# Sample-side attention scores, MoBA and cross: rows regrouped by head across the PSUM quadrants, with the matching query, probability and output layouts

A Trainium2 kernel in raw Bass, reviewed for correctness before it was run.

## The reference

~~~python
import functools
import jax, jax.numpy as jnp
from jax import lax
import numpy as np
D_MODEL = 1024
BATCH = 1
SEQ = 512
DEPTH = 1
DEC_BATCH = 8
DEC_SEQ = 4
PAST_LEN = 512
PAGE_SIZE = 128
MIX_WIDTH = D_MODEL
HG_HEADS = 4
HG_DIM = (MIX_WIDTH // 2) // HG_HEADS
HG_WIDTH = HG_HEADS * HG_DIM
HG_CHUNK = 32
MB_HEADS = 8
MB_DIM = (MIX_WIDTH - HG_WIDTH) // MB_HEADS
MB_WIDTH = MB_HEADS * MB_DIM
MB_BLOCK = 256
MB_TOPK = 3
MB_QBLK = 64
IN_WIDTHS = (HG_WIDTH, HG_WIDTH, HG_WIDTH, HG_WIDTH, MB_WIDTH, MB_WIDTH, MB_WIDTH)
IN_PROJ = sum(IN_WIDTHS)
MEM_LEN = 256
XA_HEADS = 4
XA_DIM = D_MODEL // XA_HEADS
N_GROUPS = 4
EXP_PER_GROUP = 8
N_EXPERTS = N_GROUPS * EXP_PER_GROUP
EXP_TOPK = 2
D_EXPERT = D_MODEL
MOE_BLK = 128
RMS_EPS = 1e-6
kernel_name = 'hymba_hgrn2_moba_hmoe_step'
def _rmsnorm(x, g):
    xf = x.astype(jnp.float32)
    y = xf * lax.rsqrt(jnp.mean(xf * xf, axis=-1, keepdims=True) + RMS_EPS)
    return (y * g.astype(jnp.float32)).astype(x.dtype)
def _alibi_slopes(n):
    return np.power(2.0, -8.0 * np.arange(1, n + 1) / n).astype(np.float32)
def _hgrn2_chunked(q, k, logf, v, s0):
    B, T, H, K = q.shape
    c = min(HG_CHUNK, T)
    n = -(-T // c)
    pad = n * c - T
    def prep(a):
        a = jnp.pad(a.astype(jnp.float32), ((0, 0), (0, pad), (0, 0), (0, 0)))
        return jnp.moveaxis(a.reshape(B, n, c, H, a.shape[-1]), 1, 0)
    tri = jnp.tril(jnp.ones((c, c), bool))[None, :, :, None, None]
    def step(S, blk):
        qc, kc, lc, vc = blk
        b = jnp.cumsum(lc, axis=1)
        decay = jnp.exp(jnp.where(tri, b[:, :, None] - b[:, None, :], -jnp.inf))
        att = jnp.einsum('bthk,bshk,btshk->bhts', qc, kc, decay)
        o = (jnp.einsum('bhts,bshv->bthv', att, vc)
             + jnp.einsum('bthk,bhkv->bthv', qc * jnp.exp(b), S))
        bl = b[:, -1]
        S = (jnp.exp(bl)[..., None] * S
             + jnp.einsum('bshk,bshv->bhkv', kc * jnp.exp(bl[:, None] - b), vc))
        return S, o
    S, o = lax.scan(step, s0.astype(jnp.float32), (prep(q), prep(k), prep(logf), prep(v)))
    o = jnp.moveaxis(o, 0, 1).reshape(B, n * c, H, v.shape[-1])[:, :T]
    return o, S
def _moba_seq(q, k, v, p0):
    T = q.shape[0]
    L = k.shape[0]
    nb = -(-L // MB_BLOCK)
    padk = nb * MB_BLOCK - L
    kb = jnp.pad(k, ((0, padk), (0, 0), (0, 0))).astype(jnp.float32).reshape(nb, MB_BLOCK, MB_HEADS, MB_DIM)
    vb = jnp.pad(v, ((0, padk), (0, 0), (0, 0))).astype(jnp.float32).reshape(nb, MB_BLOCK, MB_HEADS, MB_DIM)
    kb_h = jnp.moveaxis(kb, 2, 0)
    vb_h = jnp.moveaxis(vb, 2, 0)
    kmean = jnp.mean(kb, axis=1)
    kk = max(1, min(MB_TOPK, nb - 1))
    qb = min(MB_QBLK, T)
    nq = -(-T // qb)
    padq = nq * qb - T
    qp = jnp.pad(q.astype(jnp.float32), ((0, padq), (0, 0), (0, 0))).reshape(nq, qb, MB_HEADS, MB_DIM)
    pos = (p0 + jnp.minimum(jnp.arange(nq * qb), T - 1)).reshape(nq, qb)
    slopes = jnp.asarray(_alibi_slopes(MB_HEADS))
    heads = jnp.arange(MB_HEADS)[:, None, None]
    offs = jnp.arange(MB_BLOCK)
    blk_ids = jnp.arange(nb)
    scale = MB_DIM ** -0.5
    def qstep(args):
        qq, pp = args
        blk = pp // MB_BLOCK
        gate = jnp.einsum('qhd,nhd->hqn', qq, kmean)
        gate = jnp.where(blk_ids[None, None, :] < blk[None, :, None], gate, -jnp.inf)
        _, sel = lax.top_k(gate, kk)
        valid = sel < blk[None, :, None]
        ksel = kb_h[heads, sel]
        vsel = vb_h[heads, sel]
        dist_sel = (pp[None, :, None, None] - (sel[..., None] * MB_BLOCK + offs)).astype(jnp.float32)
        s_sel = jnp.einsum('qhd,hqjsd->hqjs', qq, ksel) * scale - slopes[:, None, None, None] * dist_sel
        s_sel = jnp.where(valid[..., None], s_sel, -jnp.inf).reshape(MB_HEADS, qb, kk * MB_BLOCK)
        kown = kb[blk]
        vown = vb[blk]
        kpos = blk[:, None] * MB_BLOCK + offs
        dist_own = (pp[:, None] - kpos).astype(jnp.float32)
        s_own = jnp.einsum('qhd,qshd->hqs', qq, kown) * scale - slopes[:, None, None] * dist_own[None]
        s_own = jnp.where((kpos <= pp[:, None])[None], s_own, -jnp.inf)
        p = jax.nn.softmax(jnp.concatenate([s_sel, s_own], axis=-1), axis=-1)
        o = (jnp.einsum('hqs,hqsd->qhd', p[..., :kk * MB_BLOCK],
                        vsel.reshape(MB_HEADS, qb, kk * MB_BLOCK, MB_DIM))
             + jnp.einsum('hqs,qshd->qhd', p[..., kk * MB_BLOCK:], vown))
        return o
    o = lax.map(qstep, (qp, pos))
    return o.reshape(nq * qb, MB_HEADS, MB_DIM)[:T].astype(q.dtype)
def _moba_prompt(q, k, v):
    return lax.map(lambda a: _moba_seq(a[0], a[1], a[2], 0), (q, k, v))
def _moba_sample(q, k, v, pool_k, pool_v, page_table):
    def one(a):
        qb, kn, vn, pt = a
        kp = pool_k[pt].reshape(-1, MB_HEADS, MB_DIM)
        vp = pool_v[pt].reshape(-1, MB_HEADS, MB_DIM)
        kf = jnp.concatenate([kp, kn.astype(kp.dtype)], axis=0)
        vf = jnp.concatenate([vp, vn.astype(vp.dtype)], axis=0)
        return _moba_seq(qb, kf, vf, kp.shape[0])
    return lax.map(one, (q, k, v, page_table))
def _mem_kv(mem, g_mem, w_xk, w_xv):
    B, M, _ = mem.shape
    m = _rmsnorm(mem, g_mem)
    return ((m @ w_xk).reshape(B, M, XA_HEADS, XA_DIM), (m @ w_xv).reshape(B, M, XA_HEADS, XA_DIM))
def _cross_attn(h, mk, mv, w_xq, w_xo):
    B, T, _ = h.shape
    q = (h @ w_xq).reshape(B, T, XA_HEADS, XA_DIM)
    s = jnp.einsum('bthd,bmhd->bhtm', q.astype(jnp.float32), mk.astype(jnp.float32)) * XA_DIM ** -0.5
    p = jax.nn.softmax(s, axis=-1)
    o = jnp.einsum('bhtm,bmhd->bthd', p, mv.astype(jnp.float32)).astype(h.dtype)
    return o.reshape(B, T, D_MODEL) @ w_xo
def _grouped_experts(x, eid, gates, w1, w3, w2):
    n, d = x.shape
    a = n * EXP_TOPK
    flat_e = eid.reshape(-1)
    flat_t = jnp.arange(a) // EXP_TOPK
    flat_g = gates.reshape(-1).astype(jnp.float32)
    order = jnp.argsort(flat_e)
    se = flat_e[order]
    counts = jnp.bincount(flat_e, length=N_EXPERTS)
    padc = ((counts + MOE_BLK - 1) // MOE_BLK) * MOE_BLK
    start = jnp.cumsum(counts) - counts
    pend = jnp.cumsum(padc)
    pstart = pend - padc
    dest = pstart[se] + jnp.arange(a) - start[se]
    rows = -(-(a + N_EXPERTS * (MOE_BLK - 1)) // MOE_BLK) * MOE_BLK
    nblk = rows // MOE_BLK
    row_tok = jnp.full((rows,), n, jnp.int32).at[dest].set(flat_t[order].astype(jnp.int32))
    row_g = jnp.zeros((rows,), jnp.float32).at[dest].set(flat_g[order])
    blk_e = jnp.minimum(jnp.searchsorted(pend, jnp.arange(nblk) * MOE_BLK, side='right'), N_EXPERTS - 1)
    xs = jnp.concatenate([x, jnp.zeros((1, d), x.dtype)], axis=0)[row_tok].reshape(nblk, MOE_BLK, d)
    def expert(args):
        xb, e = args
        hmid = jax.nn.silu(xb @ w1[e]) * (xb @ w3[e])
        return hmid @ w2[e]
    outs = lax.map(expert, (xs, blk_e)).reshape(rows, d).astype(jnp.float32)
    y = jnp.zeros((n + 1, d), jnp.float32).at[row_tok].add(outs * row_g[:, None])[:n]
    return y.astype(x.dtype)
def _hmoe(h, w_grp, b_grp, w_exp, b_exp, w1, w3, w2):
    B, T, D = h.shape
    x = h.reshape(B * T, D)
    n = x.shape[0]
    glog = (x @ w_grp).astype(jnp.float32) + b_grp.astype(jnp.float32)
    gw, gsel = lax.top_k(jax.nn.softmax(glog, axis=-1), 1)
    gw, gsel = gw[:, 0], gsel[:, 0]
    elog = ((x @ w_exp).astype(jnp.float32) + b_exp.astype(jnp.float32)).reshape(n, N_GROUPS, EXP_PER_GROUP)
    eprob = jax.nn.softmax(elog[jnp.arange(n), gsel], axis=-1)
    ew, esel = lax.top_k(eprob, EXP_TOPK)
    gates = gw[:, None] * ew / jnp.sum(ew, axis=-1, keepdims=True)
    eid = gsel[:, None] * EXP_PER_GROUP + esel
    return _grouped_experts(x, eid, gates, w1, w3, w2).reshape(B, T, D)
def _layer(x, s0, moba_fn, mem_k, mem_v, g_mix, w_in, lb, hg_norm, w_out, g_cross, w_xq, w_xo,
           g_ffn, w_grp, b_grp, w_exp, b_exp, w1, w3, w2):
    B, T, _ = x.shape
    h = _rmsnorm(x, g_mix)
    proj = h @ w_in
    offs = np.cumsum((0,) + IN_WIDTHS)
    hq, hf, hi, hg, mq, mk, mv = [proj[..., int(offs[j]):int(offs[j + 1])] for j in range(len(IN_WIDTHS))]
    q = jax.nn.silu(hq).reshape(B, T, HG_HEADS, HG_DIM)
    f = lb + (1.0 - lb) * jax.nn.sigmoid(hf.astype(jnp.float32))
    logf = jnp.log(f).reshape(B, T, HG_HEADS, HG_DIM)
    kh = (1.0 - f).reshape(B, T, HG_HEADS, HG_DIM)
    o, s_new = _hgrn2_chunked(q, kh, logf, hi.reshape(B, T, HG_HEADS, HG_DIM), s0)
    o = _rmsnorm(o, hg_norm) * jax.nn.silu(hg.reshape(B, T, HG_HEADS, HG_DIM).astype(jnp.float32))
    mk4 = mk.reshape(B, T, MB_HEADS, MB_DIM)
    mv4 = mv.reshape(B, T, MB_HEADS, MB_DIM)
    att = moba_fn(mq.reshape(B, T, MB_HEADS, MB_DIM), mk4, mv4)
    mix = jnp.concatenate([o.reshape(B, T, HG_WIDTH).astype(x.dtype),
                           att.reshape(B, T, MB_WIDTH).astype(x.dtype)], axis=-1) @ w_out
    x = x + mix
    x = x + _cross_attn(_rmsnorm(x, g_cross), mem_k, mem_v, w_xq, w_xo)
    x = x + _hmoe(_rmsnorm(x, g_ffn), w_grp, b_grp, w_exp, b_exp, w1, w3, w2)
    return x, s_new, mk4, mv4
def setup_inputs(seed: int = 0) -> dict:
    key = jax.random.key(seed)
    ks = jax.random.split(key, 32)
    f32 = jnp.float32
    n_pages = PAST_LEN // PAGE_SIZE
    used = DEC_BATCH * n_pages
    n_phys = used + max(1, used // 4)
    def nrm(i, shape, scale=1.0):
        return jax.random.normal(ks[i], shape, f32) * scale
    def gain(i, shape):
        return 1.0 + 0.02 * jax.random.normal(ks[i], shape, f32)
    page_table = jax.random.permutation(ks[7], n_phys)[:used].reshape(DEC_BATCH, n_pages).astype(jnp.int32)
    return {
        'x_prompt': nrm(0, (BATCH, SEQ, D_MODEL)),
        'x_sample': nrm(1, (DEC_BATCH, DEC_SEQ, D_MODEL)),
        'state_hgrn': nrm(2, (DEPTH, DEC_BATCH, HG_HEADS, HG_DIM, HG_DIM), 0.5),
        'cache_moba_k': nrm(3, (DEPTH, n_phys, PAGE_SIZE, MB_HEADS, MB_DIM)),
        'cache_moba_v': nrm(4, (DEPTH, n_phys, PAGE_SIZE, MB_HEADS, MB_DIM)),
        'cache_mem_k': nrm(5, (DEPTH, DEC_BATCH, MEM_LEN, XA_HEADS, XA_DIM)),
        'cache_mem_v': nrm(6, (DEPTH, DEC_BATCH, MEM_LEN, XA_HEADS, XA_DIM)),
        'page_table': page_table,
        'mem_prompt': nrm(8, (BATCH, MEM_LEN, D_MODEL)),
        'g_mix': gain(9, (DEPTH, D_MODEL)),
        'w_in': nrm(10, (DEPTH, D_MODEL, IN_PROJ), D_MODEL ** -0.5),
        'hg_lb': nrm(11, (DEPTH + 1, HG_WIDTH), 0.5),
        'hg_norm': gain(12, (DEPTH, HG_DIM)),
        'w_out': nrm(13, (DEPTH, MIX_WIDTH, D_MODEL), MIX_WIDTH ** -0.5),
        'g_cross': gain(14, (DEPTH, D_MODEL)),
        'g_mem': gain(15, (DEPTH, D_MODEL)),
        'w_xq': nrm(16, (DEPTH, D_MODEL, D_MODEL), D_MODEL ** -0.5),
        'w_xk': nrm(17, (DEPTH, D_MODEL, D_MODEL), D_MODEL ** -0.5),
        'w_xv': nrm(18, (DEPTH, D_MODEL, D_MODEL), D_MODEL ** -0.5),
        'w_xo': nrm(19, (DEPTH, D_MODEL, D_MODEL), D_MODEL ** -0.5),
        'g_ffn': gain(20, (DEPTH, D_MODEL)),
        'w_grp': nrm(21, (DEPTH, D_MODEL, N_GROUPS), D_MODEL ** -0.5),
        'b_grp': nrm(22, (DEPTH, N_GROUPS), 0.01),
        'w_exp': nrm(23, (DEPTH, D_MODEL, N_EXPERTS), D_MODEL ** -0.5),
        'b_exp': nrm(24, (DEPTH, N_EXPERTS), 0.01),
        'w1': nrm(25, (DEPTH, N_EXPERTS, D_MODEL, D_EXPERT), D_MODEL ** -0.5),
        'w3': nrm(26, (DEPTH, N_EXPERTS, D_MODEL, D_EXPERT), D_MODEL ** -0.5),
        'w2': nrm(27, (DEPTH, N_EXPERTS, D_EXPERT, D_MODEL), D_EXPERT ** -0.5),
        'g_final': gain(28, (D_MODEL,)),
    }
def reference(x_prompt, x_sample, state_hgrn, cache_moba_k, cache_moba_v, cache_mem_k, cache_mem_v,
              page_table, mem_prompt, g_mix, w_in, hg_lb, hg_norm, w_out, g_cross, g_mem, w_xq, w_xk,
              w_xv, w_xo, g_ffn, w_grp, b_grp, w_exp, b_exp, w1, w3, w2, g_final):
    lbs = jnp.cumsum(jax.nn.softmax(hg_lb.astype(jnp.float32), axis=0), axis=0)
    xp, xs = x_prompt, x_sample
    sp_l, kp_l, vp_l, mk_l, mv_l, ss_l, ks_l, vs_l = [], [], [], [], [], [], [], []
    for l in range(DEPTH):
        lw = (g_mix[l], w_in[l], lbs[l], hg_norm[l], w_out[l], g_cross[l], w_xq[l], w_xo[l], g_ffn[l],
              w_grp[l], b_grp[l], w_exp[l], b_exp[l], w1[l], w3[l], w2[l])
        mkp, mvp = _mem_kv(mem_prompt, g_mem[l], w_xk[l], w_xv[l])
        s0 = jnp.zeros((xp.shape[0], HG_HEADS, HG_DIM, HG_DIM), jnp.float32)
        xp, sp, kp, vp = _layer(xp, s0, _moba_prompt, mkp, mvp, *lw)
        moba_s = functools.partial(_moba_sample, pool_k=cache_moba_k[l], pool_v=cache_moba_v[l],
                                   page_table=page_table)
        xs, ss, ks_, vs_ = _layer(xs, state_hgrn[l], moba_s, cache_mem_k[l], cache_mem_v[l], *lw)
        sp_l.append(sp); kp_l.append(kp); vp_l.append(vp); mk_l.append(mkp); mv_l.append(mvp)
        ss_l.append(ss); ks_l.append(ks_); vs_l.append(vs_)
    y_prompt = _rmsnorm(xp, g_final)
    y_sample = _rmsnorm(xs, g_final)
    return (y_prompt, y_sample,
            jnp.stack(sp_l).astype(x_prompt.dtype), jnp.stack(kp_l), jnp.stack(vp_l),
            jnp.stack(mk_l), jnp.stack(mv_l),
            jnp.stack(ss_l).astype(state_hgrn.dtype), jnp.stack(ks_l), jnp.stack(vs_l))
_drawn_inputs = setup_inputs
def setup_inputs(seed=0):
    import zlib
    import numpy as np
    out = dict(_drawn_inputs(seed))
    spreads = {}
    factors = {'g_cross': 8.0, 'g_mem': 2.854, 'b_grp': 15.006, 'b_exp': 9.492, 'g_final': 7.44}
    for name, (base, spread) in spreads.items():
        noise = np.random.default_rng([zlib.crc32(name.encode()), seed]).standard_normal(out[name].shape)
        drawn = base * np.exp(spread * noise) if base else spread * noise
        out[name] = __import__('jax').numpy.asarray(drawn.astype(out[name].dtype))
    for name, factor in factors.items():
        out[name] = (out[name] * factor).astype(out[name].dtype)
    return out
~~~

## The kernel before

This version passed the check below.

Parts that the change does not touch are left out, as marked.

~~~python
from contextlib import ExitStack
import numpy as np
import concourse.bass as bass
from concourse import mybir
F32 = mybir.dt.float32
U32 = mybir.dt.uint32
I32 = mybir.dt.int32
ACT = mybir.ActivationFunctionType
ALU = mybir.AluOpType
AX = mybir.AxisListType.X
P = 128
D = 1024
KC = D // P
SEQ = 512
NT = SEQ // P
NB, NQ = 8, 4
NS = NB * NQ
TOK = SEQ + NS
TILES = [(i, P) for i in range(NT)] + [(NT, NS)]
HG, HD = 4, 128
CH, SUB = 32, 8
NCH = SEQ // CH
MB, MD = 8, 64
PAGE, NPG, NPHYS = 128, 4, 40
PAST = NPG * PAGE
XH, XD, MEM = 4, 256, 256
MT = MEM // P
NG, EPG = 4, 8
NE = NG * EPG
CAP = 64
XBLK = 16
NONE = 1 << 14
NBLK = NE + XBLK
EPS = 1e-6
NEG = -1e30
def constants():
# ... lines 37 to 40 left out
    tt = t % P
    c["c_maskd"] = ((p[:, None] // SUB == tt[None] // SUB) & (p[:, None] <= tt[None]))
    off = np.zeros((P, 3, SEQ // CH, SUB))
    for j in range(1, CH // SUB):
        for ch in range(NCH):
            s0 = (ch % (P // CH)) * CH
            off[s0:s0 + j * SUB, j - 1, ch, :] = 1
    c["c_masko"] = off.reshape(P, 3 * SEQ // CH * SUB)
    r = np.arange(NS)
    ms = (r[:, None] // NQ == r[None] // NQ) & (r[:, None] <= r[None])
    c["c_masks"] = np.tile(ms, (HG, 1))
    c["c_bsel"] = (p[:, None] % NS // NQ == np.arange(NB)[None])
    scan = np.ones(TOK)
    scan[0:SEQ:CH] = 0
    scan[SEQ::NQ] = 0
    c["c_scan"] = np.broadcast_to(scan, (P, TOK))
    x = np.arange(SEQ + SEQ - P)[None] - p[:, None] - (SEQ - P)
    c["c_alibi"] = np.where(x <= 0, x, NEG)
    b, h, q = p // 32, (p % 32) // NQ, p % NQ
    slope = 2.0 ** (-(h + 1.0))
    sb = np.full((P, PAST + 2 * NS), NEG)
    sb[:, :PAST] = -slope[:, None] * (PAST + q[:, None] - np.arange(PAST)[None])
    for g in range(2):
        for k in range(NS):
            ok = (k // NQ == 4 * g + b) & (k % NQ <= q)
            sb[:, PAST + NS * g + k] = np.where(ok, -slope * (q - k % NQ), NEG)
    c["c_sbias"] = sb
    c["c_before"] = (p[:, None] < p[None])
    c["c_ones"] = np.ones((P, P))
    c["c_iota"] = np.broadcast_to(np.arange(P), (P, P))
    c["c_tokid"] = np.arange(5)[None] * P + p[:, None] - NONE
    c["c_steps"] = np.broadcast_to(CAP * np.arange(1, 9), (P, 8))
    return {k: np.ascontiguousarray(v, dtype=np.float32) for k, v in c.items()}
OUTS = [("y_prompt", (1, SEQ, D)), ("y_sample", (NB, NQ, D)), ("hg_prompt", (1, 1, HG, HD, HD)),
        ("mk_prompt", (1, 1, SEQ, MB, MD)), ("mv_prompt", (1, 1, SEQ, MB, MD)),
        ("xk_prompt", (1, 1, MEM, XH, XD)), ("xv_prompt", (1, 1, MEM, XH, XD)),
        ("hg_sample", (1, NB, HG, HD, HD)), ("mk_sample", (1, NB, NQ, MB, MD)),
        ("mv_sample", (1, NB, NQ, MB, MD))]
IN = {"hq": 0, "hf": 1, "hi": 2, "hg": 3, "mq": 4, "mk": 5, "mv": 6}
WBLOCKS = [("w_in", IN[n], n) for n in ("mk", "hf", "hq", "mq", "mv", "hg", "hi")] + \
# ... lines 81 to 83 left out
WPOS = {n: i for i, (_, _, n) in enumerate(WBLOCKS)}
LAST_HALF = [NT] + list(range(NT))
X1_HALF = [0, 1, 2, 3, NT]
CROSS_ORDER = [("XS", 0), ("XS", 1), ("XPT", 0), ("XS", 2), ("XOT", 0), ("XPT", 1), ("XS", 3), ("XOT", 1),
               ("XPT", 2), ("XPT", 3), ("XOT", 2), ("XOT", 3)]
PIECES = [(0, 0), (NT, 6), (1, 6), (2, 0), (3, 6)]
DRAINED = {2: 2, 4: 3}
LAST_BANKS = [0, 2, 4, 6, 0]
BANKS = (0, 1, 2, 3, 4, 5, 7)
RING = len(BANKS)
def plan_jobs():
    jobs = []
    def add(eng, *name):
        jobs.append((name, eng))
    def turned(what, tiles):
        for i, _ in tiles:
            add("A", what, i, 0)
# ... lines 101 to 107 left out
    for i, _ in TILES:
        turned("hT", TILES[i:i + 1])
        if i:
            add("A", "mk", i - 1)
# ... lines 112 to 117 left out
    all_of("A", "mq")
    all_of("A", "mkT")
    weights_inside(0)
    all_of("A", "mv")
# ... lines 122 to 234 left out
class Banks:
    def __init__(self, nc, psum, sem):
        self.psum = psum
        self.jobs = plan_jobs()
# ... lines 239 to 271 left out
def step_kernel(nc, a):
    with ExitStack() as ctx:
        def sb(name, shape, dt=F32):
            return ctx.enter_context(nc.sbuf_tensor(name, shape, dt))
        def sem(name):
            return ctx.enter_context(nc.semaphore(name))
# ... lines 278 to 315 left out
        psum_t = ctx.enter_context(nc.psum_tensor("psum", [P, 8, 512], F32))
        psum = [psum_t[:, n, :] for n in range(8)]
        tok_rows = nc.dram_tensor("tok_rows", [TOK, D], F32, kind="Internal").ap()
# ... lines 319 to 365 left out
        PACKED = P * NT * (NT + 1) // 2
# ... lines 367 to 436 left out
        J = Banks(nc, psum, sem)
# ... lines 438 to 490 left out
        CONSTS = [(ident, "c_ident"), (maskd, "c_maskd"), (masko, "c_masko"), (masks, "c_masks"),
# ... lines 492 to 494 left out
        NCONST = 16 * (len(CONSTS) - 1 + 2)
# ... lines 496 to 532 left out
        def _(sp):
# ... lines 534 to 566 left out
            sp.wait_ge(qx_done, 1)
            J.wait_filled(sp, "S", MB - 1, NT - 1)
            key_pages(1)
            J.wait_filled(sp, "OT", 3)
# ... lines 571 to 592 left out
            for tag in ("xq1", "xo0", "xo1"):
                weights(tag)
            J.wait_filled(sp, "XS", XH - 1, 1)
            mem_values(range(3, 4))
            J.wait_filled(sp, "XOs", 0, 1)
            mem_values(range(4, 8))
            J.wait_filled(sp, "XOs", 1, 1)
            for r in range(2, 6):
                sp.dma_start(moe_place(r, 0), moe_chunk(r, int(r < 4))).then_inc(wm_in[r], 16)
# ... lines 602 to 732 left out
        def _(act):
# ... lines 734 to 740 left out
            def norm_root(n, src, junk=None):
                r = src.shape[0]
                rstd_root(n, src, D, hn[n % 2][0:r, :] if junk is None else junk)
            def evac(out, *name, view=None):
                J.wait_filled(act, *name)
                src = J.bank(*name)
                J.empties(act.activation(out, view(src) if view else src, ACT.Copy), *name)
            def sample_rows(*what):
                evac(srows[:, :], *what, "rows", view=lambda s: s[:, 0:P])
            def turned(what, i):
                evac(hT[:, 0:4, tok(i)], what, i, 0,
                     view=lambda s: s.rearrange("p (k t) -> p k t", k=4)[:, :, 0:rows(i)])
# ... lines 753 to 796 left out
            def head_exps(h):
# ... lines 798 to 807 left out
                act.activation(dl[:, h, 0:NCH], b3[:, :, CH - 1], ACT.Exp).then_inc(hga, 1)
                act.activation(dl[:, h, NCH:NCH + NB], bs[:, :, NQ - 1], ACT.Exp).then_inc(hga, 1)
                act.activation(hgt["lf"], hgt["b"], ACT.Exp).then_inc(hga, 1)
            sample_rows("mq")
# ... lines 812 to 1013 left out
            def mem_keys_turned(b):
                if b >= 2:
                    act.wait_ge(sc_full, NB // 2 + b // 2)
                for c in (0, 2):
                    evac(xkT[b % 2][:, 2 * c:2 * c + 2, :], "XKT", b, c, view=lambda s: s.rearrange("p (k t) -> p k t", k=2))
            def mem_exps(g):
                act.wait_ge(xs_max, 2 * XH + g + 1)
                act.activation(xsx, psum[6][:, 0:MEM], ACT.Exp, bias=stat[:, 1, 0:1], accum_out=stat[:, 2, 0:1])\
                    .then_inc(xs_exp, 1)
            def mem_probs(g):
                if g:
                    J.wait_filled(act, "XOs", g - 1, 1)
                evac(xptS, "XPt", g, view=lambda s: s[:, 0:MT * P].rearrange("p (j n) -> p j n", j=MT))
            def mem_out(g):
# ... lines 1028 to 1064 left out
            def gate_exp(j, c):
                u = c % 2
                act.wait_ge(up_used, 8 * j + 4 * (c + 1))
                if reused(j, c):
                    act.wait_ge(up_free, 2 * j + (c - 1))
                act.activation(he[u], psum[2 + 2 * u], ACT.Exp, scale=-1.0).then_inc(up_exp, 1)
            def down(j, c, late=False):
                u = c % 2
                act.wait_ge(ht_full, 2 * j + (c + 1))
                act.activation(heT[u].rearrange("p c t -> p (c t)"), psum[6], ACT.Copy).then_inc(ht_free, 1)
                act.wait_ge(down_used, 4 * j + 2 * (c + 1))
                act.activation((late_ys if late else ys)[u], psum[7], ACT.Copy).then_inc(y_free, 1)
            def pair(j):
                gate_exp(j, 0)
# ... lines 1079 to 1116 left out
        def _(dve):
            st = Steps(v_step)
            def v(ins):
                st.did(ins)
                st.settle(dve)
            def evac(out, *name, view=None):
                J.wait_filled(dve, *name)
                src = J.bank(*name)
# ... lines 1125 to 1130 left out
            def norm_scale(n, src, out):
# ... lines 1132 to 1134 left out
                dve.scalar_tensor_tensor(out=out, in0=src, scalar=y, in1=gain[0:r, :], op0=ALU.mult, op1=ALU.mult)\
                    .then_inc(normed, 1)
            def turned(what, i):
                evac(hT[:, 4:8, tok(i)], what, i, 1,
                     view=lambda s: s.rearrange("p (k t) -> p k t", k=4)[:, :, 0:rows(i)])
# ... lines 1140 to 1172 left out
            def decayed(h):
# ... lines 1174 to 1181 left out
                st.did(dve.tensor_tensor(cut(t["ta"], SUB, 0, SEQ), b8,
                                         b8[:, :, 3:4].to_broadcast([P, SEQ // SUB, SUB]), ALU.subtract))
                b4 = cut(t["bc"], NQ, SEQ, TOK)
                st.did(dve.tensor_tensor(cut(t["ta"], NQ, SEQ, TOK), b4,
                                         b4[:, :, 1:2].to_broadcast([P, NB, NQ]), ALU.subtract))
                bj = t["b"][:, 0:SEQ].rearrange("p (c j u) -> p j c u", j=CH // SUB, u=SUB)
                qo = t["qo"].rearrange("p (j c u) -> p j c u", j=3, u=SUB)
# ... lines 1189 to 1196 left out
                st.did(dve.tensor_tensor(cut(t["dec"], CH, 0, SEQ), b32[:, :, CH - 1:CH].to_broadcast([P, NCH, CH]),
                                         b32, ALU.subtract))
                bs = cut(t["b"], NQ, SEQ, TOK)
                dve.tensor_tensor(cut(t["dec"], NQ, SEQ, TOK), bs[:, :, NQ - 1:NQ].to_broadcast([P, NB, NQ]),
                                  bs, ALU.subtract).then_inc(hgd, 1)
                if h == 2:
# ... lines 1203 to 1220 left out
            def weights_inside(h):
# ... lines 1222 to 1227 left out
                for j in range(3):
                    st.did(dve.copy_predicated(a4[:, j + 1], masko[:, P * j:P * (j + 1)].bitcast(U32)
                                               .rearrange("p (c u) -> p c u", u=SUB),
                                               s[:, P * j:P * (j + 1)].rearrange("p (c u) -> p c u", u=SUB)))
                rr = slice(NS * h, NS * (h + 1))
                J.empties(dve.copy_predicated(atts[rr, rr], masks[rr, :].bitcast(U32), s[rr, 3 * P:3 * P + NS]), "atto", h)
            def gated(i):
                dve.wait_ge(exped, 6 + i)
                g = gh[:, i, :] if i < NT else ghs
                v(dve.tensor_scalar(g, g, 1.0, None, ALU.add))
                v(dve.reciprocal(g, g))
                J.empties(dve.tensor_tensor(g, J.bank("hg", i)[:, 0:(HG if i < NT else 1) * HD], g, ALU.mult), "hg", i)
                J.wait_emptied(dve, "hg", i)
                if i < NT:
                    g3 = g.rearrange("p (h v) -> p h v", h=HG)
                    st.did(dve.tensor_tensor(g3, g3, ghn[:, :].unsqueeze(1).to_broadcast([P, HG, HD]), ALU.mult))
                else:
                    st.did(dve.tensor_tensor(g, g, ghn[:, :], ALU.mult))
            def sample_queries_apart():
                J.wait_emptied(dve, "mq", 4)
                v(dve.memset(qxm.rearrange("p a b c -> p (a b c)"), 0.0))
                for h in range(MB):
                    par, c = h % 2, h // 2
                    rr = slice(64 * par, 64 * par + 64)
                    ins = dve.tensor_copy(qxm[rr, c, :, NQ * h:NQ * (h + 1)],
                                          mqT[rr, c, SEQ:TOK].rearrange("p (b t) -> p b t", t=NQ))
                ins.then_inc(qx_done, 1)
            gate_share(0)
            for h in range(HG):
                decayed(h)
                if h < HG - 1:
                    gate_share(h + 1)
                if h == 2:
                    gated(1)
                    gated(2)
                    gated(3)
                weights_inside(h)
                if h == 1:
                    sample_queries_apart()
                if h == 2:
                    gated(4)
            for i in range(MT):
                evac(memT[:, 4:8, P * i:P * (i + 1)], "memT", i, 1, view=lambda s: s.rearrange("p (k t) -> p k t", k=4))
            def mem_evac(n, i):
                dst = memv[:, i, 512 * (n % 2):512 * (n % 2 + 1)] if n >= 2 else memk[n][:, i, :]
# ... lines 1273 to 1328 left out
            def sample_hgrn_queries_apart():
# ... lines 1330 to 1332 left out
                for h in range(HG):
                    q = qh[:, h, SEQ:TOK]
                    dve.tensor_copy(qx[:, h, 0:252].rearrange("p (b m) -> p b m", m=36)[:, :, 0:NQ],
                                    q[:, 0:NS - NQ].rearrange("p (b t) -> p b t", t=NQ))
                    ins = dve.tensor_copy(qx[:, h, 252:256], q[:, NS - NQ:NS])
                ins.then_inc(qkx_done, 1)
            for p in range(MB // 2):
                pair_scores(p)
                for c in range(P // CH):
# ... lines 1342 to 1344 left out
                if p == 2:
                    for c in (1, 3):
                        evac(memkT[:, 2 * c:2 * c + 2, :], "memKT", c, view=lambda s: s.rearrange("p (k t) -> p k t", k=2))
                mem_evac(p, 1)
                gate_applied(p)
            J.wait_filled(dve, "S", MB - 1, NT - 1)
            J.wait_emptied(dve, "hi", NT)
            for n in range(2):
# ... lines 1353 to 1366 left out
            def keys_turned(b):
                if b >= 2:
                    dve.wait_ge(sc_full, b // 2)
                for c in (1, 3):
                    evac(kT[b % 2][:, c, :], "KT", b, c)
            def sample_probs(g):
                dve.wait_ge(sc_full, 2 * g + 2)
                if g:
                    J.wait_filled(dve, "Ptn", g - 1)
                dve.tensor_tensor(sx[:, 0:PAST], sbias[:, 0:PAST], psum[6], ALU.add).then_inc(sc_free, 1)
                J.wait_filled(dve, "Sn", g)
                J.empties(dve.tensor_tensor(sx[:, PAST:], sbias[:, PAST + NS * g:PAST + NS * (g + 1)],
                                            J.bank("Sn", g)[:, 0:NS], ALU.add), "Sn", g)
                J.wait_emptied(dve, "Sn", g)
                dve.wait_ge(sc_free, g + 1)
                softmax_stats(sx, 0, ss_max)
                probs(sx, 0, ss_exp, g + 1, ss_prob)
            def new_probs_turned(g):
                if g:
                    J.wait_filled(dve, "Os", g - 1)
                evac(ptn[0:NS, :], "Ptn", g, view=lambda s: s[0:NS, 0:P])
            def out_turned(g):
                J.wait_filled(dve, "OsT", g)
                s = J.bank("OsT", g).rearrange("p (c b m) -> p c b m", c=4, b=4)
                for h in range(MB):
                    rr = slice(64 * (h % 2), 64 * (h % 2) + 64)
                    ins = dve.tensor_copy(mixT[rr, 4 + h // 2, SEQ + 16 * g:SEQ + 16 * (g + 1)]
                                          .rearrange("p (b t) -> p b t", b=4), s[rr, h // 2, :, NQ * h:NQ * (h + 1)])
                J.empties(ins, "OsT", g)
            def add_rows(tag, half, i):
                J.wait_filled(dve, tag, half, i)
                x = xr[0:rows(i), i, 512 * half:512 * (half + 1)]
                if i < NT:
                    ins = dve.tensor_tensor(x, x, J.bank(tag, half, i), ALU.add)
                else:
                    for n in range(4):
                        c = slice(P * n, P * (n + 1))
                        ins = dve.tensor_tensor(x[:, c], x[:, c], J.bank(tag, half, i)[NS * n:NS * (n + 1), 0:P], ALU.add)
                J.empties(ins, tag, half, i)
# ... lines 1406 to 1439 left out
            cross_norm(0)
            turned("h2T", 0)
            cross_norm(1)
            out_turned(1)
            add_rows("x1", 1, 2)
            turned("h2T", 1)
            cross_norm(2)
            add_rows("x1", 0, NT)
            add_rows("x1", 1, 3)
            turned("h2T", 2)
            cross_norm(3)
            add_rows("x1", 1, NT)
            turned("h2T", 3)
            cross_norm(4)
            for half in range(2):
                for c in (1, 3):
                    J.wait_filled(dve, "xq", half, c)
                    J.empties(dve.tensor_scalar(qT[:, 4 * half + c, 0:SEQ], J.bank("xq", half, c), XD ** -0.5, None,
                                                ALU.mult), "xq", half, c)
                    if half == 0 and c == 1:
                        turned("h2T", NT)
            def cross_stats(h):
                for i2 in range(2):
# ... lines 1463 to 1475 left out
                for k in range(MT):
                    if h >= 2:
                        J.wait_filled(dve, "XOT", h - 2, 1)
                    evac(xpt[h % 2][:, k, :], "XPT", h, k)
            cross_stats(0)
            cross_shares(0)
            cross_stats(1)
            cross_probs_turned(0)
            cross_shares(1)
            cross_stats(2)
            cross_shares(2)
            cross_probs_turned(1)
            cross_stats(3)
            cross_shares(3)
            cross_probs_turned(2)
            cross_probs_turned(3)
            J.wait_filled(dve, "XPT", XH - 1, MT - 1)
            v(dve.memset(part(flat, TAIL + 6144, KC * NB * 32), 0.0))
            for h in range(XH):
                for c in (2 * h, 2 * h + 1):
                    ins = dve.tensor_copy(qxx[:, c, :, NQ * h:NQ * (h + 1)],
                                          qT[:, c, SEQ:TOK].rearrange("p (b t) -> p b t", t=NQ))
            ins.then_inc(qx_done, 1)
            def mem_keys_turned(b):
                if b >= 2:
                    dve.wait_ge(sc_full, NB // 2 + b // 2)
                for c in (1, 3):
                    evac(xkT[b % 2][:, 2 * c:2 * c + 2, :], "XKT", b, c, view=lambda s: s.rearrange("p (k t) -> p k t", k=2))
            def mem_probs(g):
                dve.wait_ge(sc_full, NB // 2 + 2 * g + 2)
                if g:
                    J.wait_filled(dve, "XPt", g - 1)
                softmax_stats(psum[6][:, 0:MEM], 0, xs_max)
                probs(xsx, 0, xs_exp, g + 1, xs_prob)
            def mem_out(g):
                if g:
                    J.wait_filled(dve, "XOsT", g - 1, 1)
                evac(xosb[:, 1, :], "XOs", g, 1)
            def mem_out_turned(g):
                for half in range(2):
                    J.wait_filled(dve, "XOsT", g, half)
                    s = J.bank("XOsT", g, half).rearrange("p (c b m) -> p c b m", c=4, b=4)
                    for h in (2 * half, 2 * half + 1):
                        for u in range(2):
                            ins = dve.tensor_copy(oT_tiles[NT][:, 2 * h + u, 16 * g:16 * (g + 1)]
                                                  .rearrange("p (b t) -> p b t", b=4),
                                                  s[:, 2 * (h % 2) + u, :, NQ * h:NQ * (h + 1)])
                    J.empties(ins, "XOsT", g, half)
            for b in range(4):
                mem_keys_turned(b)
            mem_probs(0)
            mem_keys_turned(4)
            mem_out(0)
            mem_keys_turned(5)
            mem_out_turned(0)
            mem_keys_turned(6)
            mem_keys_turned(7)
            mem_probs(1)
            mem_out(1)
            R = rt
            m = R["m"].rearrange("p (k i e) -> p k i e", k=2, i=5)
            eid, rk = (R[name].rearrange("p (k i) -> p k i", k=2) for name in ("eid", "rk"))
            ge = R["ge"].rearrange("p (i n) -> p i n", n=NG)
            def lists(r, n):
                return iota[0:r, 0:n].unsqueeze(1).to_broadcast([r, 2, n])
            def row_scale(n):
                r = rows(LAST_HALF[n])
                y = slice(12 + n, 13 + n)
                dve.wait_ge(rooted, 13 + n)
                root, mean, tmp = y0[0:r, y], ss[0:r, y], [nt[0:r, k, y] for k in range(3)]
# ... lines 1546 to 1616 left out
            dve.wait_ge(tabled, 1)
            dve.tensor_scalar(table[:, 0:NE // 2], psum[6][:, 0:NE // 2], float(NONE), None, ALU.add).then_inc(routed, 1)
            J.wait_filled(dve, "counts")
            J.empties(dve.tensor_copy(R["cnt"], J.bank("counts")[:, 0:NE]), "counts")
# ... lines 1621 to 1652 left out
            dve.tensor_tensor(R["ohr"].rearrange("p (a n) -> p a n", n=CAP),
                              iota[:, 0:CAP].unsqueeze(1).to_broadcast([P, 10, CAP]),
                              R["rr"].unsqueeze(2).to_broadcast([P, 10, CAP]), ALU.is_equal).then_inc(slots_placed, 1)
            def gates_made():
                dve.wait_ge(r_exp, 2)
# ... lines 1658 to 1707 left out
            def gated_product(j, c):
# ... lines 1709 to 1714 left out
                dve.wait_ge(dve_moe, step + 2)
                dve.tensor_tensor(he[u], he[u], psum[2 + 2 * u], ALU.mult).then_inc(dve_moe, 1)
                dve.wait_ge(dve_moe, step + 3)
                if reused(j, c):
                    dve.wait_ge(ht_full, 2 * j + (c - 1))
                dve.tensor_tensor(h2[u], he[u], psum[3 + 2 * u], ALU.mult).then_inc(up_free, 1)
            def pair(j):
                gated_product(j, 0)
# ... lines 1723 to 1761 left out
        def _(pe):
# ... lines 1763 to 1845 left out
            for c in range(5):
                J.wait_free(pe, "mkT", c)
                s = J.bank("mkT", c)
                for n in range(4):
# ... lines 1850 to 1887 left out
            MEM_TAGS = ("xk0", "xk1", "xv0", "xv1")
# ... lines 1889 to 1929 left out
            def values_of(c):
                J.wait_free(pe, "OT", c)
                J.wait_emptied(pe, "PT", 2 * c + 1, NT - 1)
                for k in range(NT):
                    for par in range(2):
                        hh = 2 * c + par
                        ins = pe.matmul(J.bank("OT", c)[64 * par:64 * par + 64, P * k:SEQ],
                                        mv[:, k, MD * hh:MD * (hh + 1)], pt[par][k],
                                        start=(k == 0), stop=(k == NT - 1), skip_group_check=True)
                J.fills(ins, "OT", c)
            def heads_out(i):
                J.wait_free(pe, "o", i)
                J.wait_emptied(pe, "U", 4 * i + 2)
                for h in range(HG):
                    c0 = slice(HD * h, HD * (h + 1))
                    s = J.bank("o", i)
                    ins = pe.matmul(s[:, c0], att[:, h, tok(i)], vh[:, i, c0], start=True, stop=True)
                    for c in range(P // CH):
                        n = i * (P // CH) + c
                        if n:
                            ins = pe.matmul(s[CH * c:CH * (c + 1), c0], qh[:, h, CH * n:CH * (n + 1)], state[:, n % 6, h, :],
                                            start=False, stop=True, skip_group_check=True)
                J.fills(ins, "o", i)
            for i in range(MT):
# ... lines 1954 to 1956 left out
            J.wait_emptied(pe, "atto", HG - 1)
            for p in range(MB // 2 + 1):
                if p:
                    probs_turned_of(2 * p - 2)
                    probs_turned_of(2 * p - 1)
                    values_of(p - 1)
                if p < MB // 2:
                    scores_of(p)
                    if p == 0:
# ... lines 1966 to 1978 left out
            s = J.bank("o", NT)
            pe.matmul(s[:, 0:HD], atts[:, :], vhs, start=True, stop=False, skip_group_check=True)
            for b in range(NB):
                for h in range(HG):
                    ins = pe.matmul(s[NS * h:NS * (h + 1), 0:HD], qx[:, h, NS * b:NS * (b + 1)], s0[:, b, h, :],
                                    start=False, stop=(b == NB - 1), skip_group_check=True)
            J.fills(ins, "o", NT)
            def sample_states(numbers):
                pe.wait_ge(qkx_done, 2)
                for n in numbers:
                    half, h = n // HG, n % HG
                    rr = slice(NS * h, NS * (h + 1))
                    J.wait_free(pe, "Us", n)
                    J.fills(pe.matmul(J.bank("Us", n), kds[rr, :], vhx[half][rr, :, :], start=True, stop=True,
                                      tile_position=(NS * h, 0)), "Us", n)
            def keys_turned(b):
                pe.wait_ge(k_in[b % 3], 16 * NPG * (b // 3 + 1))
                for c in range(4):
                    J.wait_free(pe, "KT", b, c)
                    for j in range(NPG):
                        ins = pe.transpose(J.bank("KT", b, c)[:, P * j:P * (j + 1)], kbuf[b % 3][:, j, P * c:P * (c + 1)],
                                           ident[:, :])
                    J.fills(ins, "KT", b, c)
            def scores(b0):
                if b0 == 4:
                    pe.wait_ge(sc_free, 1)
                J.wait_emptied(pe, "KT", b0 + 1, 2)
                J.wait_emptied(pe, "KT", b0 + 1, 3)
                for c in range(4):
                    for b in (b0, b0 + 1):
                        ins = pe.matmul(psum[6][32 * (b % 4):32 * (b % 4) + 32, :], qxm[:, c, b, :], kT[b % 2][:, c, :],
                                        start=(c == 0), stop=(c == 3), skip_group_check=True)
                ins.then_inc(sc_full, 1)
            def new_scores(g):
                J.wait_free(pe, "Sn", g)
                for c in range(4):
                    for b in range(4 * g, 4 * g + 4):
                        q = slice(32 * (b % 4), 32 * (b % 4) + 32)
                        ins = pe.matmul(J.bank("Sn", g)[q, 0:NS], qxm[:, c, b, :], mkT[:, c, SEQ:TOK], start=(c == 0),
                                        stop=(c == 3), skip_group_check=True)
                J.fills(ins, "Sn", g)
            def probs_turned(g):
                pe.wait_ge(ss_prob, g + 1)
                J.wait_free(pe, "Pt", g)
                for j in range(NPG):
                    ins = pe.transpose(J.bank("Pt", g)[:, P * j:P * (j + 1)], sx[:, P * j:P * (j + 1)], ident[:, :])
                J.fills(ins, "Pt", g)
                J.wait_free(pe, "Ptn", g)
                ins = pe.transpose(J.bank("Ptn", g)[0:NS, 0:P], sx[:, PAST:], ident[:, :])
                J.fills(ins, "Ptn", g)
            def sample_out(g):
                J.wait_free(pe, "Os", g)
                J.wait_emptied(pe, "Pt", g)
                J.wait_emptied(pe, "Ptn", g)
                pe.wait_ge(v_in, 16 * NPG * 4 * (g + 1))
                s = J.bank("Os", g)
                ins = pe.matmul(s, ptn[0:NS, :], mvs[0:NS, :], start=True, stop=True, skip_group_check=True)
                for j in range(NPG):
                    for b in range(4):
                        ins = pe.matmul(s[32 * b:32 * b + 32, :], ptS[:, j, 32 * b:32 * b + 32], vbuf[b][:, j, :],
                                        start=False, stop=True, skip_group_check=True)
                J.fills(ins, "Os", g)
            def out_turned(g):
                J.wait_free(pe, "OsT", g)
                J.wait_emptied(pe, "Os", g)
                for c in range(4):
                    ins = pe.transpose(J.bank("OsT", g)[:, P * c:P * (c + 1)], osb[:, P * c:P * (c + 1)], ident[:, :])
                J.fills(ins, "OsT", g)
            def rows_summed(half, i):
                rows_of(("x1", half, i), i, weights(f"o{half}"), mixT)
            def cross_turn(n):
                turn("h2T", X1_HALF[n], 7 + n, 8 + n, hnx[n % 2])
            sample_states(range(4))
            keys_turned(0)
            sample_states(range(4, 8))
            keys_turned(1)
            for i in range(NT):
                turn_heads(i)
# ... lines 2057 to 2115 left out
            def cross_scores(h):
                for i2 in range(2):
                    J.wait_free(pe, "XS", h, i2)
                    for u in range(2):
                        for c in range(2):
                            ins = pe.matmul(J.bank("XS", h, i2)[:, MEM * u:MEM * (u + 1)], qT[:, 2 * h + c, tok(2 * i2 + u)],
                                            memkT[:, 2 * h + c, :], start=(c == 0), stop=(c == 1))
                    J.fills(ins, "XS", h, i2)
# ... lines 2124 to 2147 left out
            cross_probs_turned(3)
            cross_out(2)
            cross_out(3)
            def mem_keys_turned(b):
                pe.wait_ge(xk_in[b % 3], 16 * (b // 3 + 1))
                for c in range(4):
                    J.wait_free(pe, "XKT", b, c)
                    for n in range(4):
                        k, i = 2 * c + n // 2, n % 2
                        ins = pe.transpose(J.bank("XKT", b, c)[:, P * n:P * (n + 1)], xkbuf[b % 3][:, i, P * k:P * (k + 1)], ident[:, :])
                    J.fills(ins, "XKT", b, c)
            def mem_scores(b0):
                if b0 == 0:
                    pe.wait_ge(sc_free, 2)
                if b0 == 4:
                    pe.wait_ge(xs_exp, 1)
                J.wait_emptied(pe, "XKT", b0 + 1, 2)
                J.wait_emptied(pe, "XKT", b0 + 1, 3)
                for c in range(KC):
                    for b in (b0, b0 + 1):
                        ins = pe.matmul(psum[6][32 * (b % 4):32 * (b % 4) + 32, 0:MEM], qxx[:, c, b, :], xkT[b % 2][:, c, :],
                                        start=(c == 0), stop=(c == KC - 1), skip_group_check=True)
                ins.then_inc(sc_full, 1)
            def mem_probs_turned(g):
                pe.wait_ge(xs_prob, NT * XH + g + 1)
                J.wait_free(pe, "XPt", g)
                for j in range(MT):
                    ins = pe.transpose(J.bank("XPt", g)[:, P * j:P * (j + 1)], xsx[:, P * j:P * (j + 1)], ident[:, :])
                J.fills(ins, "XPt", g)
            def mem_out(g):
                J.wait_emptied(pe, "XPt", g)
                pe.wait_ge(xv_in, 16 * 4 * (g + 1))
                for half in range(2):
                    J.wait_free(pe, "XOs", g, half)
                    for j in range(MT):
                        for b in range(4):
                            ins = pe.matmul(J.bank("XOs", g, half)[32 * b:32 * b + 32, :], xptS[:, j, 32 * b:32 * b + 32],
                                            xvbuf[b][:, j, 512 * half:512 * (half + 1)], start=(j == 0), stop=(j == MT - 1),
                                            skip_group_check=True)
                    J.fills(ins, "XOs", g, half)
            def mem_out_turned(g):
                for half in range(2):
                    J.wait_free(pe, "XOsT", g, half)
                    J.wait_emptied(pe, "XOs", g, half)
                    for c in range(4):
                        ins = pe.transpose(J.bank("XOsT", g, half)[:, P * c:P * (c + 1)], xosb[:, half, P * c:P * (c + 1)],
                                           ident[:, :])
                    J.fills(ins, "XOsT", g, half)
            mem_keys_turned(0)
            mem_keys_turned(1)
            mem_keys_turned(2)
            pe.wait_ge(qx_done, 2)
            mem_scores(0)
            mem_keys_turned(3)
            mem_scores(2)
# ... lines 2203 to 2234 left out
            def ranks(n):
# ... lines 2236 to 2238 left out
                s = J.bank("rank", n)
                ins = pe.matmul(s[0:r, 0:NE], before[0:r, 0:r], ms[0:r, n, :], start=True, stop=(n == 0), skip_group_check=True)
                if n:
                    ins = pe.matmul(s[0:r, 0:NE], ones[:, 0:r], cs[:, n - 1, :], start=False, stop=True, skip_group_check=True)
                J.fills(ins, "rank", n)
            def counts():
# ... lines 2245 to 2248 left out
            def into_table(n):
                r = rows(LAST_HALF[n])
                pe.wait_ge(placed, n + 1)
                for k in range(2):
                    for u in range(2):
                        ins = pe.matmul(psum[6][CAP * u:CAP * (u + 1), 0:NE // 2], ohr[0:r, n, k, :],
                                        mt[0:r, n, k, :].rearrange("p (c u) -> p u c", u=2)[:, u, :],
                                        start=(n == 0 and k == 0), stop=(n == NT and k == 1), skip_group_check=True)
# ... lines 2257 to 2421 left out
INS = ["x_prompt", "x_sample", "state_hgrn", "cache_moba_k", "cache_moba_v", "cache_mem_k", "cache_mem_v", "page_table",
       "mem_prompt", "g_mix", "w_in", "hg_lb", "hg_norm", "w_out", "g_cross", "g_mem", "w_xq", "w_xk", "w_xv", "w_xo",
       "g_ffn", "w_grp", "b_grp", "w_exp", "b_exp", "w1", "w3", "w2", "g_final"]
def kernel(**inputs):
# ... lines 2426 to 2431 left out
    aps = {name: nc.dram_tensor(name, x.shape, mybir.dt.from_np(x.dtype), kind="ExternalInput").ap()
           for name, x in arrays.items()}
    for name, shape in OUTS:
        aps[name] = nc.dram_tensor(name, shape, F32, kind="ExternalOutput").ap()
# ... lines 2436 to 2439 left out
~~~

## The change

The sample queries' scores used to give each of four samples its own 32-partition quadrant of the score bank. The change gives each quadrant to a pair of MoBA heads, or to one cross-attention head, and interleaves the four samples within it. Consecutive matmuls then cycle over all four quadrants and sum over the samples through zero-padded query columns. The bias constant follows the new row order. The old sample-major order returns through stride-4 views of the turned probabilities, so the value matmuls still write one quadrant per sample.

~~~diff
--- before.py
+++ after.py
@@ -55,9 +55,9 @@
     scan[SEQ::NQ] = 0
     c["c_scan"] = np.broadcast_to(scan, (P, TOK))
     x = np.arange(SEQ + SEQ - P)[None] - p[:, None] - (SEQ - P)
     c["c_alibi"] = np.where(x <= 0, x, NEG)
-    b, h, q = p // 32, (p % 32) // NQ, p % NQ
+    b, h, q = p % 4, p // 16, p // 4 % NQ
     slope = 2.0 ** (-(h + 1.0))
     sb = np.full((P, PAST + 2 * NS), NEG)
     sb[:, :PAST] = -slope[:, None] * (PAST + q[:, None] - np.arange(PAST)[None])
     for g in range(2):
@@ -1245,13 +1245,13 @@
                     st.did(dve.tensor_tensor(g, g, ghn[:, :], ALU.mult))
             def sample_queries_apart():
                 J.wait_emptied(dve, "mq", 4)
                 v(dve.memset(qxm.rearrange("p a b c -> p (a b c)"), 0.0))
-                for h in range(MB):
-                    par, c = h % 2, h // 2
-                    rr = slice(64 * par, 64 * par + 64)
-                    ins = dve.tensor_copy(qxm[rr, c, :, NQ * h:NQ * (h + 1)],
-                                          mqT[rr, c, SEQ:TOK].rearrange("p (b t) -> p b t", t=NQ))
+                for b in range(NB):
+                    for par in range(2):
+                        rr = slice(64 * par, 64 * par + 64)
+                        ins = dve.tensor_copy(qxm[rr, :, b, 16 * par:16 * par + 16].rearrange("p c (t n) -> p n c t", n=4)[:, b % 4],
+                                              mqT[rr, :, SEQ + NQ * b:SEQ + NQ * (b + 1)])
                 ins.then_inc(qx_done, 1)
             gate_share(0)
             for h in range(HG):
                 decayed(h)
@@ -1383,9 +1383,10 @@
                 probs(sx, 0, ss_exp, g + 1, ss_prob)
             def new_probs_turned(g):
                 if g:
                     J.wait_filled(dve, "Os", g - 1)
-                evac(ptn[0:NS, :], "Ptn", g, view=lambda s: s[0:NS, 0:P])
+                evac(ptn[0:NS, :].rearrange("p (b m) -> p b m", b=4), "Ptn", g,
+                     view=lambda s: s[0:NS, 0:P].rearrange("p (m b) -> p b m", b=4))
             def out_turned(g):
                 J.wait_filled(dve, "OsT", g)
                 s = J.bank("OsT", g).rearrange("p (c b m) -> p c b m", c=4, b=4)
                 for h in range(MB):
@@ -1490,12 +1491,11 @@
             cross_probs_turned(2)
             cross_probs_turned(3)
             J.wait_filled(dve, "XPT", XH - 1, MT - 1)
             v(dve.memset(part(flat, TAIL + 6144, KC * NB * 32), 0.0))
-            for h in range(XH):
-                for c in (2 * h, 2 * h + 1):
-                    ins = dve.tensor_copy(qxx[:, c, :, NQ * h:NQ * (h + 1)],
-                                          qT[:, c, SEQ:TOK].rearrange("p (b t) -> p b t", t=NQ))
+            for b in range(NB):
+                ins = dve.tensor_copy(qxx[:, :, b, 0:16].rearrange("p c (t n) -> p n c t", n=4)[:, b % 4],
+                                      qT[:, :, SEQ + NQ * b:SEQ + NQ * (b + 1)])
             ins.then_inc(qx_done, 1)
             def mem_keys_turned(b):
                 if b >= 2:
                     dve.wait_ge(sc_full, NB // 2 + b // 2)
@@ -1518,9 +1518,9 @@
                     for h in (2 * half, 2 * half + 1):
                         for u in range(2):
                             ins = dve.tensor_copy(oT_tiles[NT][:, 2 * h + u, 16 * g:16 * (g + 1)]
                                                   .rearrange("p (b t) -> p b t", b=4),
-                                                  s[:, 2 * (h % 2) + u, :, NQ * h:NQ * (h + 1)])
+                                                  s[:, 2 * (h % 2) + u, :, 8 * h:8 * h + NQ])
                     J.empties(ins, "XOsT", g, half)
             for b in range(4):
                 mem_keys_turned(b)
             mem_probs(0)
@@ -2003,20 +2003,19 @@
                 if b0 == 4:
                     pe.wait_ge(sc_free, 1)
                 J.wait_emptied(pe, "KT", b0 + 1, 2)
                 J.wait_emptied(pe, "KT", b0 + 1, 3)
-                for c in range(4):
-                    for b in (b0, b0 + 1):
-                        ins = pe.matmul(psum[6][32 * (b % 4):32 * (b % 4) + 32, :], qxm[:, c, b, :], kT[b % 2][:, c, :],
-                                        start=(c == 0), stop=(c == 3), skip_group_check=True)
+                for b in (b0, b0 + 1):
+                    for c in range(4):
+                        ins = pe.matmul(psum[6][32 * c:32 * c + 32, :], qxm[:, c, b, :], kT[b % 2][:, c, :],
+                                        start=(b % 4 == 0), stop=(b % 4 == 3), skip_group_check=True)
                 ins.then_inc(sc_full, 1)
             def new_scores(g):
                 J.wait_free(pe, "Sn", g)
-                for c in range(4):
-                    for b in range(4 * g, 4 * g + 4):
-                        q = slice(32 * (b % 4), 32 * (b % 4) + 32)
-                        ins = pe.matmul(J.bank("Sn", g)[q, 0:NS], qxm[:, c, b, :], mkT[:, c, SEQ:TOK], start=(c == 0),
-                                        stop=(c == 3), skip_group_check=True)
+                for b in range(4 * g, 4 * g + 4):
+                    for c in range(4):
+                        ins = pe.matmul(J.bank("Sn", g)[32 * c:32 * c + 32, 0:NS], qxm[:, c, b, :], mkT[:, c, SEQ:TOK],
+                                        start=(b % 4 == 0), stop=(b % 4 == 3), skip_group_check=True)
                 J.fills(ins, "Sn", g)
             def probs_turned(g):
                 pe.wait_ge(ss_prob, g + 1)
                 J.wait_free(pe, "Pt", g)
@@ -2030,13 +2029,14 @@
                 J.wait_free(pe, "Os", g)
                 J.wait_emptied(pe, "Pt", g)
                 J.wait_emptied(pe, "Ptn", g)
                 pe.wait_ge(v_in, 16 * NPG * 4 * (g + 1))
+                turned = ptS.rearrange("p j (m b) -> p j b m", b=4)
                 s = J.bank("Os", g)
                 ins = pe.matmul(s, ptn[0:NS, :], mvs[0:NS, :], start=True, stop=True, skip_group_check=True)
                 for j in range(NPG):
                     for b in range(4):
-                        ins = pe.matmul(s[32 * b:32 * b + 32, :], ptS[:, j, 32 * b:32 * b + 32], vbuf[b][:, j, :],
+                        ins = pe.matmul(s[32 * b:32 * b + 32, :], turned[:, j, b], vbuf[b][:, j, :],
                                         start=False, stop=True, skip_group_check=True)
                 J.fills(ins, "Os", g)
             def out_turned(g):
                 J.wait_free(pe, "OsT", g)
@@ -2162,12 +2162,13 @@
                 if b0 == 4:
                     pe.wait_ge(xs_exp, 1)
                 J.wait_emptied(pe, "XKT", b0 + 1, 2)
                 J.wait_emptied(pe, "XKT", b0 + 1, 3)
-                for c in range(KC):
-                    for b in (b0, b0 + 1):
-                        ins = pe.matmul(psum[6][32 * (b % 4):32 * (b % 4) + 32, 0:MEM], qxx[:, c, b, :], xkT[b % 2][:, c, :],
-                                        start=(c == 0), stop=(c == KC - 1), skip_group_check=True)
+                for b in (b0, b0 + 1):
+                    for u in range(2):
+                        for h in range(XH):
+                            ins = pe.matmul(psum[6][32 * h:32 * h + 32, 0:MEM], qxx[:, 2 * h + u, b, :], xkT[b % 2][:, 2 * h + u, :],
+                                            start=(b % 4 == 0 and u == 0), stop=(b % 4 == 3 and u == 1), skip_group_check=True)
                 ins.then_inc(sc_full, 1)
             def mem_probs_turned(g):
                 pe.wait_ge(xs_prob, NT * XH + g + 1)
                 J.wait_free(pe, "XPt", g)
@@ -2176,13 +2177,14 @@
                 J.fills(ins, "XPt", g)
             def mem_out(g):
                 J.wait_emptied(pe, "XPt", g)
                 pe.wait_ge(xv_in, 16 * 4 * (g + 1))
+                turned = xptS.rearrange("p j (m b) -> p j b m", b=4)
                 for half in range(2):
                     J.wait_free(pe, "XOs", g, half)
                     for j in range(MT):
                         for b in range(4):
-                            ins = pe.matmul(J.bank("XOs", g, half)[32 * b:32 * b + 32, :], xptS[:, j, 32 * b:32 * b + 32],
+                            ins = pe.matmul(J.bank("XOs", g, half)[32 * b:32 * b + 32, :], turned[:, j, b],
                                             xvbuf[b][:, j, 512 * half:512 * (half + 1)], start=(j == 0), stop=(j == MT - 1),
                                             skip_group_check=True)
                     J.fills(ins, "XOs", g, half)
             def mem_out_turned(g):
~~~

## The check

The check is the build for the chip, then a run in the instruction-level simulator with its race detector on. The run must end, and the outputs must be finite and agree with the reference within bounds. The ways it can end:

A. it passes
B. a data race: two accesses to the same memory (SBUF, PSUM or DRAM) that nothing orders, a PSUM bank conflict among them
C. a semaphore race: a wait that different increments can meet, or an increment or clear that is not ordered with a wait and can change what the wait sees
D. deadlock or hang: instructions wait on each other for ever, whether the build finds the cycle, the simulator stops, or the run times out
E. NaN or inf turns up in an output or on the way
F. wrong values: finite, but they differ from the reference by more than the check allows
G. a read of memory that was never written or still holds another tile's data, or an access out of bounds
H. the build refuses the kernel: no space, an operand or instruction that the hardware rules do not allow, or a check of the builder such as low-precision accumulation
I. the chip stops the program with an error

## The review, before the run

The greatest risk is one layout that is produced and consumed in about ten places, so each was worked out first.

**MoBA rows.** The query copy writes column `16*par + 4*t + b%4` of `qxm[:, c, b, :]`. The matmul puts it at partition `32*c + 16*par + 4*t + b%4`, which is `16*h + 4*q + b` with h = 2c+par. The constant decodes `p % 4, p // 16, p // 4 % NQ`, which agrees. `c_sbias` uses these for the slope, the past distance and the new-key mask `k // NQ == 4 * g + b`. `c_bsel` and `c_masks` belong to the HGRN path and keep their own layout.

**Sum over samples.** A column for sample b is non-zero only in slot b of `qxm`, and only on the 64 partitions of its parity. The full memset is settled by `v(...)` before the copies. Adding the other three samples therefore adds exact zeros, since the keys are finite.

**Turned probabilities.** Column p is 4·(4h+q)+b, so `"p j (m b) -> p j b m"` selects m = 4h+q for sample b. The output lands at `32*b + 4h + q`, which the unchanged `out_turned` expects. `ptn` gets the same permutation at evacuation: out [32,4,32], in [32,4,32]. The full-width `ptn` matmul and the per-sample ones therefore agree on rows.

**Cross rows.** The partition is 32h+4t+b, which is 4·(8h+t)+b, so m = 8h+t. `mem_out_turned` now reads `8 * h:8 * h + NQ`, at most 28 of 32. The unused rows score zero and give a finite softmax, as the unused rows did before.

**PSUM flags.** Each quadrant of `psum[6]` holds one group. It starts at b%4==0 (and u==0 for cross) and stops at b%4==3 (and u==1). The first matmul in each quadrant clears only that quadrant's bits, as the Trainium skill's PSUM page states for the zero region. The group stays open from `scores(0)` to `scores(2)`. Bank 6 is not in `BANKS`, so ring jobs cannot touch it in between. An explicit user of bank 6 in the omitted lines would already have to be kept clear of the two quadrants that `scores(0)` filled before.

**Reuse of bank 6.** `scores(0)` now writes all four quadrants, two of them earlier than before.
- `scores(4)` waits `sc_free` 1, which the DVE add that reads the whole bank increments.
- `mem_scores(0)` waits `sc_free` 2.
- `mem_scores(4)` waits `xs_exp` 1. ACT signals that after reading the bank, and ACT waited for the DVE maximum first.
- No reader of an upper quadrant is left outside these waits.

**Counts.** `sc_full` still rises once per call: four MoBA calls, then four cross calls. The waits `2 * g + 2` and `NB // 2 + 2 * g + 2` still mean both halves of a group are done. The `kT` and `xkT` reuse waits are unchanged and hold, because the increment sits on the last matmul. `qx_done` still rises twice, each time on the last copy.

**DVE copies.** The copies for different b interleave in address but share no element. The kernel already writes `hT[:, 0:4, tok(i)]` in interleaved strips, so strided disjoint writes are accepted. Shapes are [64,4,4] and [128,8,4] on both sides, assuming `mqT` has 4 chunks and `qT` has 8, as their indexing shows. Input and output share partitions.

**Operand legality.** `turned[:, j, b]` is a stationary operand of 32 columns with step 4. The TensorE page's fast-weight-load range allows steps far beyond that, and partition step and start are unchanged. Partial indexing after a permuting rearrange already occurs in `a4[:, j + 1]`. The local name `turned` shadows nothing that these PE functions use.

**Numerics.** The products are the same, with zeros added.

Least trust: the strided stationary operand together with `ptS.rearrange`, because the definition of `ptS` is not shown. Next is the group left open across calls on bank 6.

A 90%, B 2%, C 0.5%, D 0.5%, E 0.5%, F 4%, G 0.5%, H 1.5%, I 0.5%.

Forecast: A.

## The result

The version passed the check. It also gave the right result on a Trainium2 chip.

## Which parts matter

Each of these was run through the same check:

- the change without its part at lines 1522 to 2010 (from `s[:, 2 * (h % 2) + u, :, NQ * h:NQ * (h + 1)])`) of the kernel before: gave wrong values ("output 0 (1, 512, 1024): relative error 5.967e-06 (under 2e-2 is asked for); farthest at (0, 369, 588): 8.846664428710938 for 8.847250938415527 / output 1 (8, 4, 1024): relative error 6.455e-01 (under 2e-2 is asked for); farthest at (4, 3, 333): -6.535468578338623 for 16.00045394897461 / output 2 (1, 1, 4, 128, 128): relative error 2.968e-06 (under 2e-2 is asked for); farthest at (0, 0, 0, 117, 121): -0.7028821706771851 for -0.7028943300247192")
- the change without its part at lines 2038 to 2169 (from `ins = pe.matmul(s[32 * b:32 * b + 32, :], ptS[:, j, 32 * b:32 * b + 32`) of the kernel before: gave wrong values ("output 0 (1, 512, 1024): relative error 5.967e-06 (under 2e-2 is asked for); farthest at (0, 369, 588): 8.846664428710938 for 8.847250938415527 / output 1 (8, 4, 1024): relative error 7.045e-01 (under 2e-2 is asked for); farthest at (5, 2, 1015): -9.767166137695312 for 13.013840675354004 / output 2 (1, 1, 4, 128, 128): relative error 2.968e-06 (under 2e-2 is asked for); farthest at (0, 0, 0, 117, 121): -0.7028821706771851 for -0.7028943300247192")

## Why

It holds because every place that writes or reads the new row order uses the same order, and because what one sample's matmuls now add to another sample's rows in PSUM is exact zeros.

**MoBA rows.** The query copy puts sample b, head 2c+par, query t in column `16 * par + 4t + b % 4` of `qxm[:, c, b, :]`. The matmul writes `psum[6][32 * c:32 * c + 32, :]`, so the row is 16h + 4t + b%4. The constant `b, h, q = p % 4, p // 16, p // 4 % NQ` decodes exactly that. Had the old decode stayed, slopes and new-key masks would have met the wrong rows (not run).

**Zero padding.** All four samples of a group now add into the same 32 rows. That is right only because `qxm` and `qxx` are cleared whole and each sample fills its own stride-4 slot. A copy that sent every sample to the same slot would mix samples (not run).

**Start flags.** The accumulation now runs over samples, so the flags became `start=(b % 4 == 0)` and, for the cross part, `start=(b % 4 == 0 and u == 0)`. Each quadrant gets one start and one stop per group of four samples. Keeping `start=(c == 0)` would have cleared quadrant 0 for every sample and left quadrants 1 to 3 without a start (not run).

**Return to sample order.** Row 4m+b is picked out for sample b by `"p j (m b) -> p j b m"`, so the value matmul lands at 32b + m. For MoBA m = 4h+q, which the unchanged `out_turned` reads at `NQ * h`. `ptn` is permuted the same way when it is copied out, so both matmuls of `sample_out` agree on rows. For cross attention m = 8h+t, hence `8 * h:8 * h + NQ`. The old slice at 4h would read unused rows for h = 1 and head 1's rows for h = 2.

**Bank 6 across calls.** A group stays open from the first call to the second.
- Bank 6 is not in `BANKS`, so ring jobs stay out.
- The next group waits for the readers: `pe.wait_ge(sc_free, 1)`, `pe.wait_ge(sc_free, 2)`, `pe.wait_ge(xs_exp, 1)`.
- `sc_full` still rises once per call, so the old thresholds keep their meaning. The race detector reported nothing.

**What the runs decide.** The first partial run put back the old slice in `mem_out_turned` and the old loop in `scores`. Output 1, the sample output, came out with relative error 6.455e-01. In the old loop the heads of one parity, which now share columns, would be summed into one row.

The second put back the old operand in `sample_out` and the old loop in `mem_scores`, and gave 7.045e-01. There all four heads of a sample would share columns and be summed.

In both runs outputs 0 and 2 had errors of 5.967e-06 and 2.968e-06. The mismatch shows in the sample output and not in those two prompt outputs. No race or hang is reported for either run: these two half-converted layouts were reported as wrong values.

**Not settled.** Each partial run left out one MoBA piece and one cross piece together, so neither shows a single line's effect. The constant, the `ptn` permutation, the zero fill and the flags were not run alone. Whether the new order is faster is not shown.

## On a chip

A simulator pass leaves open whether the chip's accumulation bits behave the same over a group held open across two calls, and whether it reads the stride-4 stationary operand the same way. The chip run gave the right result, which answers both for that run. This rests on the stated chip result and the code; no timing is shown.

## The review in hindsight

The forecast was right. What decided it was carrying the row formula with numbers from copy to matmul, constant, turned view and output slice, for both attentions: 16h + 4q + b, and 32h + 4t + b. The partial runs agree that these pieces depend on each other. The second step was following the start flag per quadrant and each reader of bank 6.

One support was unsound. The review cleared `turned[:, j, b]` with "The TensorE page's fast-weight-load range allows steps far beyond that". That page gives the mode only to 128 weights of a dtype other than FP32, and this operand has 32 columns, so the range says nothing about it. The conclusion was right, and the accepted build and the chip run support it.

The argument about other users of bank 6 was also thinner than it read. Being clear of the two quadrants that `scores(0)` filled before does not by itself clear the two that it now fills earlier. The passed check, which compares values and runs with the race detector on, closed that.

## What to carry to other kernels

When a change reorders rows on partitions, write the row formula once and check it at every producer and consumer: query padding, bias constant, each turned view, each output slice. Leaving parts of this one out gave finite, wrong values confined, among the outputs printed, to the sample output. When the accumulated index changes, recount start and stop per bank and quadrant, and check that every term added from elsewhere is an exact zero.
